# Gated-delta group pipeline: the PSUM bank for the key-norm sums, the waits around it, and the placement of two small steps on ScalarE and VectorE

A Trainium2 kernel in raw Bass, reviewed for correctness before it was run.

## The reference

~~~python
import math
import jax, jax.numpy as jnp
from jax import lax
import numpy as np
D_MODEL = 2048
BATCH = 1
SEQ = 256
DEPTH = 2
DEC_BATCH = 8
DEC_SEQ = 1
PAST_LEN = 2048
PAGE_SIZE = 128
N_A_LAYERS = DEPTH // 2
N_B_LAYERS = DEPTH - N_A_LAYERS
DN_HEAD_DIM = 128
DN_QK_HEADS = D_MODEL // 128
DN_V_HEADS = 2 * DN_QK_HEADS
DN_KEY_DIM = DN_QK_HEADS * DN_HEAD_DIM
DN_VAL_DIM = DN_V_HEADS * DN_HEAD_DIM
DN_CONV_DIM = 2 * DN_KEY_DIM + DN_VAL_DIM
DN_CONV_W = 4
DN_CHUNK = 64
DN_IN_DIM = DN_CONV_DIM + DN_VAL_DIM + 2 * DN_V_HEADS
SWA_HEAD_DIM = 64
SWA_HEADS = D_MODEL // SWA_HEAD_DIM
SWA_KV_HEADS = SWA_HEADS // 8
SWA_GROUP = SWA_HEADS // SWA_KV_HEADS
SWA_Q_DIM = SWA_HEADS * SWA_HEAD_DIM
SWA_KV_DIM = SWA_KV_HEADS * SWA_HEAD_DIM
WINDOW = 128
ATTN_SCALE = SWA_HEAD_DIM ** -0.5
REL_BUCKETS = 32
REL_MAX_DIST = 128
D_FF = -(-8 * D_MODEL // (3 * 256)) * 256
EPS = 1e-6
kernel_name = 'yoco_gated_deltanet_swa_sink_step'
def rms_norm(x, g):
    x32 = x.astype(jnp.float32)
    y = x32 * lax.rsqrt(jnp.mean(x32 * x32, axis=-1, keepdims=True) + EPS)
    return (y * g.astype(jnp.float32)).astype(x.dtype)
def l2_normalize(x):
    x32 = x.astype(jnp.float32)
    return x32 * lax.rsqrt(jnp.sum(x32 * x32, axis=-1, keepdims=True) + EPS)
def swiglu_ffn(h, w_gate_up, w_down):
    gate, up = jnp.split(h @ w_gate_up, 2, axis=-1)
    return (jax.nn.silu(gate) * up) @ w_down
def gated_delta_chunked(q, k, v, g, beta):
    B, L, H, dk = q.shape
    dv = v.shape[-1]
    C = DN_CHUNK
    N = L // C
    def to_chunks(t):
        return jnp.moveaxis(t.reshape((B, N, C, H) + t.shape[3:]), 3, 1)
    q, k, v, g, beta = (to_chunks(t) for t in (q, k, v, g, beta))
    gc = jnp.cumsum(g, axis=-1)
    idx = jnp.arange(C)
    incl = idx[:, None] >= idx[None, :]
    strict = idx[:, None] > idx[None, :]
    diff = gc[..., :, None] - gc[..., None, :]
    decay = jnp.where(incl, jnp.exp(jnp.where(incl, diff, 0.0)), 0.0)
    kb = k * beta[..., None]
    a_mat = jnp.where(strict, jnp.einsum('bhnid,bhnjd->bhnij', kb, k) * decay, 0.0)
    eye = jnp.eye(C, dtype=jnp.float32)
    t_mat = lax.linalg.triangular_solve(a_mat + eye, jnp.broadcast_to(eye, a_mat.shape),
                                        left_side=True, lower=True)
    u = t_mat @ (v * beta[..., None])
    w = t_mat @ (kb * jnp.exp(gc)[..., None])
    intra = jnp.einsum('bhnid,bhnjd->bhnij', q, k) * decay
    g_last = gc[..., -1]
    q_dec = q * jnp.exp(gc)[..., None]
    k_dec = k * jnp.exp(g_last[..., None] - gc)[..., None]
    def chunk_step(S, xs):
        u_n, w_n, q_n, intra_n, k_n, gl_n = xs
        v_new = u_n - w_n @ S
        o_n = q_n @ S + intra_n @ v_new
        S = S * jnp.exp(gl_n)[..., None, None] + jnp.einsum('bhcd,bhce->bhde', k_n, v_new)
        return S, o_n
    xs = tuple(jnp.moveaxis(t, 2, 0) for t in (u, w, q_dec, intra, k_dec, g_last))
    S0 = jnp.zeros((B, H, dk, dv), jnp.float32)
    S, o = lax.scan(chunk_step, S0, xs)
    o = jnp.moveaxis(o, 0, 2).reshape(B, H, L, dv).transpose(0, 2, 1, 3)
    return o, S
def gated_delta_recurrent(q, k, v, g, beta, S0):
    def token_step(S, xs):
        q_t, k_t, v_t, g_t, b_t = xs
        S = S * jnp.exp(g_t)[..., None, None]
        kv_mem = jnp.einsum('bhde,bhd->bhe', S, k_t)
        S = S + jnp.einsum('bhd,bhe->bhde', k_t, (v_t - kv_mem) * b_t[..., None])
        return S, jnp.einsum('bhde,bhd->bhe', S, q_t)
    xs = tuple(jnp.moveaxis(t, 1, 0) for t in (q, k, v, g, beta))
    S, o = lax.scan(token_step, S0, xs)
    return jnp.moveaxis(o, 0, 1), S
def deltanet_mixer(h, conv_prev, S0, w_in, conv_w, a_log, dt_bias, gnorm, w_out):
    B, L, _ = h.shape
    proj = h @ w_in
    o1 = DN_CONV_DIM
    o2 = o1 + DN_VAL_DIM
    o3 = o2 + DN_V_HEADS
    qkv_raw, z, b_raw, a_raw = proj[..., :o1], proj[..., o1:o2], proj[..., o2:o3], proj[..., o3:]
    if conv_prev is None:
        prev = jnp.zeros((B, DN_CONV_W - 1, DN_CONV_DIM), qkv_raw.dtype)
    else:
        prev = conv_prev.astype(qkv_raw.dtype)
    x_ext = jnp.concatenate([prev, qkv_raw], axis=1)
    conv = x_ext[:, 0:L] * conv_w[0]
    for j in range(1, DN_CONV_W):
        conv = conv + x_ext[:, j:j + L] * conv_w[j]
    qkv = jax.nn.silu(conv)
    rep = DN_V_HEADS // DN_QK_HEADS
    q = qkv[..., :DN_KEY_DIM].reshape(B, L, DN_QK_HEADS, DN_HEAD_DIM)
    k = qkv[..., DN_KEY_DIM:2 * DN_KEY_DIM].reshape(B, L, DN_QK_HEADS, DN_HEAD_DIM)
    v = qkv[..., 2 * DN_KEY_DIM:].reshape(B, L, DN_V_HEADS, DN_HEAD_DIM).astype(jnp.float32)
    q = jnp.repeat(l2_normalize(q) * DN_HEAD_DIM ** -0.5, rep, axis=2)
    k = jnp.repeat(l2_normalize(k), rep, axis=2)
    beta = jax.nn.sigmoid(b_raw.astype(jnp.float32))
    g = -jnp.exp(a_log.astype(jnp.float32)) * jax.nn.softplus(a_raw.astype(jnp.float32) + dt_bias.astype(jnp.float32))
    if S0 is None:
        o, S = gated_delta_chunked(q, k, v, g, beta)
    else:
        o, S = gated_delta_recurrent(q, k, v, g, beta, S0.astype(jnp.float32))
    z = z.reshape(B, L, DN_V_HEADS, DN_HEAD_DIM).astype(jnp.float32)
    o = rms_norm(o, gnorm) * jax.nn.silu(z)
    y = o.astype(h.dtype).reshape(B, L, DN_VAL_DIM) @ w_out
    return y, x_ext[:, -(DN_CONV_W - 1):], S
def t5_bucket(dist):
    d = jnp.maximum(dist, 0)
    max_exact = REL_BUCKETS // 2
    large = max_exact + (jnp.log(jnp.maximum(d, max_exact).astype(jnp.float32) / max_exact)
                         / math.log(REL_MAX_DIST / max_exact)
                         * (REL_BUCKETS - max_exact)).astype(jnp.int32)
    return jnp.where(d < max_exact, d, jnp.minimum(large, REL_BUCKETS - 1))
def sink_attention(q, k, v, dist, valid, rel_bias, sinks):
    s = jnp.einsum('...qkgd,...ckd->...kgqc', q, k, preferred_element_type=jnp.float32) * ATTN_SCALE
    bias = jnp.moveaxis(rel_bias[t5_bucket(dist)], -1, 0).reshape((SWA_KV_HEADS, SWA_GROUP) + dist.shape)
    s = jnp.where(valid, s + bias.astype(jnp.float32), -jnp.inf)
    sink = sinks.astype(jnp.float32).reshape(SWA_KV_HEADS, SWA_GROUP)[:, :, None, None]
    m = jnp.maximum(jnp.max(s, axis=-1, keepdims=True), sink)
    p = jnp.exp(s - m)
    p = p / (jnp.sum(p, axis=-1, keepdims=True) + jnp.exp(sink - m))
    return jnp.einsum('...kgqc,...ckd->...qkgd', p.astype(v.dtype), v)
def swa_prompt(q, k, v, rel_bias, sinks):
    B, L = q.shape[:2]
    nb = L // WINDOW
    qb = q.reshape(B, nb, WINDOW, SWA_KV_HEADS, SWA_GROUP, SWA_HEAD_DIM)
    pad = ((0, 0), (WINDOW, 0), (0, 0), (0, 0))
    kp = jnp.pad(k, pad).reshape(B, nb + 1, WINDOW, SWA_KV_HEADS, SWA_HEAD_DIM)
    vp = jnp.pad(v, pad).reshape(B, nb + 1, WINDOW, SWA_KV_HEADS, SWA_HEAD_DIM)
    kb = jnp.concatenate([kp[:, :-1], kp[:, 1:]], axis=2)
    vb = jnp.concatenate([vp[:, :-1], vp[:, 1:]], axis=2)
    qi = jnp.arange(WINDOW)[:, None]
    ci = jnp.arange(2 * WINDOW)[None, :]
    dist = qi + WINDOW - ci
    key_pos = jnp.arange(nb)[:, None, None] * WINDOW - WINDOW + ci
    valid = (dist >= 0) & (dist < WINDOW) & (key_pos >= 0)
    o = sink_attention(qb, kb, vb, dist, valid[:, None, None], rel_bias, sinks)
    return o.reshape(B, L, SWA_Q_DIM)
def swa_sample(q, k_all, v_all, rel_bias, sinks):
    B, T = q.shape[:2]
    Tk = k_all.shape[1]
    qi = jnp.arange(T)[:, None]
    ci = jnp.arange(Tk)[None, :]
    dist = qi + (Tk - T) - ci
    valid = (dist >= 0) & (dist < WINDOW)
    o = sink_attention(q, k_all, v_all, dist, valid, rel_bias, sinks)
    return o.reshape(B, T, SWA_Q_DIM)
def trunk(x, prompt, state_delta, state_conv, cache_k_win, cache_v_win,
          norm_mix, norm_ffn, w_in_a, conv_w_a, a_log, dt_bias, gnorm_a, w_out_a,
          norm_kv, w_kv, w_q_b, w_o_b, sinks, rel_bias, w_gate_up, w_down, norm_final):
    B, L, _ = x.shape
    new_delta, new_conv = [], []
    for i in range(N_A_LAYERS):
        h = rms_norm(x, norm_mix[i])
        y, conv_buf, S = deltanet_mixer(h, None if prompt else state_conv[i],
                                        None if prompt else state_delta[i],
                                        w_in_a[i], conv_w_a[i], a_log[i], dt_bias[i],
                                        gnorm_a[i], w_out_a[i])
        x = x + y
        x = x + swiglu_ffn(rms_norm(x, norm_ffn[i]), w_gate_up[i], w_down[i])
        new_delta.append(S)
        new_conv.append(conv_buf)
    kv = rms_norm(x, norm_kv) @ w_kv
    k_new = kv[..., :SWA_KV_DIM].reshape(B, L, SWA_KV_HEADS, SWA_HEAD_DIM)
    v_new = kv[..., SWA_KV_DIM:].reshape(B, L, SWA_KV_HEADS, SWA_HEAD_DIM)
    if prompt:
        k_all, v_all = k_new, v_new
    else:
        k_all = jnp.concatenate([cache_k_win.astype(k_new.dtype), k_new], axis=1)
        v_all = jnp.concatenate([cache_v_win.astype(v_new.dtype), v_new], axis=1)
    for j in range(N_B_LAYERS):
        i = N_A_LAYERS + j
        h = rms_norm(x, norm_mix[i])
        q = (h @ w_q_b[j]).reshape(B, L, SWA_KV_HEADS, SWA_GROUP, SWA_HEAD_DIM)
        if prompt:
            o = swa_prompt(q, k_all, v_all, rel_bias, sinks[j])
        else:
            o = swa_sample(q, k_all, v_all, rel_bias, sinks[j])
        x = x + o @ w_o_b[j]
        x = x + swiglu_ffn(rms_norm(x, norm_ffn[i]), w_gate_up[i], w_down[i])
    y = rms_norm(x, norm_final)
    return y, jnp.stack(new_delta), jnp.stack(new_conv), k_all[:, -WINDOW:], v_all[:, -WINDOW:]
def setup_inputs(seed: int = 0) -> dict:
    key = jax.random.key(seed)
    ks = jax.random.split(key, 24)
    def nrm(k, shape, scale):
        return jax.random.normal(k, shape, jnp.float32) * scale
    D = D_MODEL
    dt = jnp.exp(jax.random.uniform(ks[11], (N_A_LAYERS, DN_V_HEADS), jnp.float32,
                                    minval=math.log(1e-3), maxval=math.log(1e-1)))
    return {
        'x_prompt': nrm(ks[0], (BATCH, SEQ, D), 1.0),
        'x_sample': nrm(ks[1], (DEC_BATCH, DEC_SEQ, D), 1.0),
        'state_delta': nrm(ks[2], (N_A_LAYERS, DEC_BATCH, DN_V_HEADS, DN_HEAD_DIM, DN_HEAD_DIM), 0.05),
        'state_conv': nrm(ks[3], (N_A_LAYERS, DEC_BATCH, DN_CONV_W - 1, DN_CONV_DIM), 1.0),
        'cache_k_win': nrm(ks[4], (DEC_BATCH, WINDOW, SWA_KV_HEADS, SWA_HEAD_DIM), 1.0),
        'cache_v_win': nrm(ks[5], (DEC_BATCH, WINDOW, SWA_KV_HEADS, SWA_HEAD_DIM), 1.0),
        'norm_mix': 1.0 + nrm(ks[6], (DEPTH, D), 0.05),
        'norm_ffn': 1.0 + nrm(ks[7], (DEPTH, D), 0.05),
        'w_in_a': nrm(ks[8], (N_A_LAYERS, D, DN_IN_DIM), D ** -0.5),
        'conv_w_a': nrm(ks[9], (N_A_LAYERS, DN_CONV_W, DN_CONV_DIM), DN_CONV_W ** -0.5),
        'a_log': jnp.log(jax.random.uniform(ks[10], (N_A_LAYERS, DN_V_HEADS), jnp.float32, minval=1.0, maxval=16.0)),
        'dt_bias': dt + jnp.log(-jnp.expm1(-dt)),
        'gnorm_a': 1.0 + nrm(ks[12], (N_A_LAYERS, DN_HEAD_DIM), 0.05),
        'w_out_a': nrm(ks[13], (N_A_LAYERS, DN_VAL_DIM, D), DN_VAL_DIM ** -0.5),
        'norm_kv': 1.0 + nrm(ks[14], (D,), 0.05),
        'w_kv': nrm(ks[15], (D, 2 * SWA_KV_DIM), D ** -0.5),
        'w_q_b': nrm(ks[16], (N_B_LAYERS, D, SWA_Q_DIM), D ** -0.5),
        'w_o_b': nrm(ks[17], (N_B_LAYERS, SWA_Q_DIM, D), SWA_Q_DIM ** -0.5),
        'sinks': nrm(ks[18], (N_B_LAYERS, SWA_HEADS), 0.5),
        'rel_bias': nrm(ks[19], (REL_BUCKETS, SWA_HEADS), 0.5),
        'w_gate_up': nrm(ks[20], (DEPTH, D, 2 * D_FF), D ** -0.5),
        'w_down': nrm(ks[21], (DEPTH, D_FF, D), D_FF ** -0.5),
        'norm_final': 1.0 + nrm(ks[22], (D,), 0.05),
    }
def reference(x_prompt, x_sample, state_delta, state_conv, cache_k_win, cache_v_win,
              norm_mix, norm_ffn, w_in_a, conv_w_a, a_log, dt_bias, gnorm_a, w_out_a,
              norm_kv, w_kv, w_q_b, w_o_b, sinks, rel_bias, w_gate_up, w_down, norm_final):
    y_prompt, delta_p, conv_p, k_win_p, v_win_p = trunk(
        x_prompt, True, None, None, None, None,
        norm_mix, norm_ffn, w_in_a, conv_w_a, a_log, dt_bias, gnorm_a, w_out_a,
        norm_kv, w_kv, w_q_b, w_o_b, sinks, rel_bias, w_gate_up, w_down, norm_final)
    y_sample, delta_s, conv_s, k_win_s, v_win_s = trunk(
        x_sample, False, state_delta, state_conv, cache_k_win, cache_v_win,
        norm_mix, norm_ffn, w_in_a, conv_w_a, a_log, dt_bias, gnorm_a, w_out_a,
        norm_kv, w_kv, w_q_b, w_o_b, sinks, rel_bias, w_gate_up, w_down, norm_final)
    return (y_prompt, y_sample, delta_p, conv_p, k_win_p, v_win_p, delta_s, conv_s, k_win_s, v_win_s)
_drawn_inputs = setup_inputs
def setup_inputs(seed=0):
    import zlib
    import numpy as np
    out = dict(_drawn_inputs(seed))
    spreads = {}
    factors = {'sinks': 6.522}
    for name, (base, spread) in spreads.items():
        noise = np.random.default_rng([zlib.crc32(name.encode()), seed]).standard_normal(out[name].shape)
        drawn = base * np.exp(spread * noise) if base else spread * noise
        out[name] = __import__('jax').numpy.asarray(drawn.astype(out[name].dtype))
    for name, factor in factors.items():
        out[name] = (out[name] * factor).astype(out[name].dtype)
    return out
~~~

## The kernel before

This version passed the check below.

Parts that the change does not touch are left out, as marked.

~~~python
from contextlib import ExitStack
import concourse.bass as bass
import numpy as np
from concourse import mybir
ALU = mybir.AluOpType
ACT = mybir.ActivationFunctionType
AX = mybir.AxisListType
F32 = mybir.dt.float32
F32R = mybir.dt.float32r
ds = bass.ds
P = 128
HP = P // 2
QP = P // 4
EPS = 1e-6
CHUNK = 128
RAW = 4
ELEMS = 1024
WINDOW = 128
BUCKETS = 32
MASKED = -1e30
NCONST = 4
NHALF = 4
SEL = 8
NSEL = 2 * SEL + 8
# ... lines 25 to 52 left out
def yoco_step(nc, x_prompt, x_sample, state_delta, state_conv, cache_k, cache_v, norm_mix, norm_ffn,
# ... lines 54 to 56 left out
    D = x_prompt.shape[2]
    NP = x_prompt.shape[1]
    NB = x_sample.shape[0]
    T = NP + NB
    KT = D // P
    VH = state_delta.shape[2]
    GROUPS = VH // 2
    CT = conv_w.shape[2] // P
    FF = w_down.shape[1]
    FT = FF // P
    HEADS = sinks.shape[1]
    KV = cache_k.shape[2]
    HD = cache_k.shape[3]
    NBLK = NP // P
    QS = float(P) ** -0.5
    ATT = float(HD) ** -0.5
    assert NB == SEL and NP == 2 * CHUNK and VH == 32 and T * 4 <= 2048
    C_BA = 0
    C_IN = C_BA + 2
    C_OUT = C_IN + 12 * GROUPS
    UNIT = {"out": 2 * KT // 2, "q": 4, "o": KT // 2, "gu": KT // 2, "down": FT // 2, "kv": KT // 2}
    C_GU = [0, 0]
    C_DOWN = [0, 0]
    C_GU[0] = C_OUT + 4 * UNIT["out"]
    C_DOWN[0] = C_GU[0] + (FT // 2) * UNIT["gu"]
    C_KV = C_DOWN[0] + 4 * UNIT["down"]
    C_Q = C_KV + UNIT["kv"]
    C_O = C_Q + 8 * UNIT["q"]
    C_GU[1] = C_O + 4 * UNIT["o"]
    C_DOWN[1] = C_GU[1] + (FT // 2) * UNIT["gu"]
    C_END = C_DOWN[1] + 4 * UNIT["down"]
    SPL = 2
    X_PARTS = ((0, 2), (2, 4), (4, 8), (8, 12), (12, KT))
# ... lines 90 to 96 left out
    x_spill = nc.dram_tensor("x_spill", [P, KT * T], F32, kind="Internal").ap()
    gc_dram = nc.dram_tensor("gc_spread", [VH, NP], F32, kind="Internal").ap()
    bias_rows = nc.dram_tensor("bias_rows", [HEADS, 3 * WINDOW], F32, kind="Internal").ap()
    bias_tiles = nc.dram_tensor("bias_tiles", [HEADS, P, 3 * WINDOW], F32, kind="Internal").ap()
    ctx = ExitStack()
    with ctx:
        def sb(name, shape, dt=F32, stack=ctx):
            return stack.enter_context(nc.sbuf_tensor(name, shape, dt))
        def sem(name):
            return ctx.enter_context(nc.semaphore(name))
        lower = [ctx.enter_context(nc.psum_tensor(f"bank{i}", [P, 512], F32)) for i in range(4)]
        upper = ctx.enter_context(nc.psum_tensor("upper", [P, 4, 512], F32))
        bank = lower + [upper[:, i, :] for i in range(4)]
        B = bank[4:]
# ... lines 111 to 132 left out
        with dl:
# ... lines 134 to 166 left out
            with tail:
# ... lines 168 to 179 left out
                ET = st_("ET", [P, 4, P])
                intraT = st_("intraT", [P, 4, P])
                NT = st_("NT", [P, 4, P])
# ... lines 183 to 403 left out
        d_norm = sem("d_norm")
        d_back = sem("d_back")
        d_pT = sem("d_pT")
        d_o = sem("d_o")
        d_hi = sem("d_hi")
        d_lo = sem("d_lo")
        y_stored = sem("y_stored")
        y_turned = sem("y_turned")
        y_part = sem("y_part")
        y_even = sem("y_even")
        y_odd = sem("y_odd")
        stored = sem("stored")
        def after(eng, s, value):
            if not isinstance(value, int) or value > 0:
                eng.wait_ge(s, value)
        def score(n):
            if n % 3 < 2:
                return scores_sb[:, n % 3, :, :]
            return f_pair[:, :, :].rearrange("p a n -> p (a n)")[:, 0:6 * WINDOW].rearrange("p (h k) -> p h k", h=2)
        def bc(ap, dim, n):
            shape = list(ap.shape)
            return ap.unsqueeze(dim).broadcast_to(shape[:dim] + [n] + shape[dim:])
        def split_hi(act, c):
            q, s = c
            act.wait_ge(w_landed[s], 32 * q + 32)
            after(act, w_used, 4 * q + (s - SPL + 1))
            nc.scalar.activation(w_hi[:, s % SPL, :], w_raw[:, s, :], ACT.Copy).then_inc(hi_ready, 1)
        def split_lo(eng, c):
            q, s = c
            ops = nc.gpsimd if eng is nc.gpsimd else nc.vector
            eng.wait_ge(hi_ready, 4 * q + (s + 1))
            after(eng, w_used, 4 * q + (s - SPL + 1))
            ops.tensor_tensor(w_lo[:, s % SPL, :], w_raw[:, s, :], w_hi[:, s % SPL, :].bitcast(F32),
                                    ALU.subtract).then_inc(lo_ready, 1)
        def tiles(pe, c, tl, part=None, cut=6, ends=None, own=False):
            q, s = c
            high = lambda t: w_hi[:, s % SPL, t * P:(t + 1) * P]
            low = lambda t: w_lo[:, s % SPL, t * P:(t + 1) * P]
            if ends is not None:
                pe.wait_ge(lo_ready, 4 * q + (s + 1))
                for n, (t, bk, xh, xl, first, last) in enumerate(tl):
                    nc.tensor.matmul(bank[bk][:, 0:T], high(t), xh, start=first, stop=False)
                    nc.tensor.matmul(bank[bk][:, 0:T], high(t), xl, start=False, stop=False)
                    m = nc.tensor.matmul(bank[bk][:, 0:T], low(t), xh, start=False, stop=last)
                    if last and n < len(tl) - 1:
                        m.then_inc(ends, 1)
                m.then_inc(w_used, 1)
                return
            if part in (None, 0):
                pe.wait_ge(hi_ready, 4 * q + (s + 1))
            for t, bk, xh, xl, first, last in tl if part is None or own else tl[:cut] if part == 0 else tl[cut:]:
                nc.tensor.matmul(bank[bk][:, 0:T], high(t), xh, start=first, stop=False)
                nc.tensor.matmul(bank[bk][:, 0:T], high(t), xl, start=False, stop=False)
            if own or part != 0:
                pe.wait_ge(lo_ready, 4 * q + (s + 1))
                for t, bk, xh, xl, first, last in tl:
                    m = nc.tensor.matmul(bank[bk][:, 0:T], low(t), xh, start=False, stop=last)
            if part != 0:
                m.then_inc(w_used, 1)
# ... lines 463 to 470 left out
        def rows2(view, k, n, cols):
            return view[:, k:k + n // 2, cols], view[:, k + n // 2:k + n, cols]
        w_in_v = w_in[0].rearrange("(k p) n -> p k n", p=P)
        w_out_v = w_out[0].rearrange("(k p) n -> p k n", p=P)
# ... lines 475 to 479 left out
        U_OUT = 2
        U_GU = [U_OUT + 4, 0]
        U_DOWN = [U_GU[0] + FT // 2, 0]
        U_KV = U_DOWN[0] + 4
        U_Q = U_KV + 1
        U_O = U_Q + 8
        U_GU[1] = U_O + 4
        U_DOWN[1] = U_GU[1] + FT // 2
        U_END = U_DOWN[1] + 4
        STAGE = {"ffn0": 0, "kv": 1, "mix1": 1, "ffn1": 2, "final": 3}
        GAIN = {"ffn0": 2, "kv": 4, "mix1": 1, "ffn1": 3}
        def split_count(which, n):
            return 1 + {"ffn0": n, "mix1": 4 + n if n < 3 else 11, "kv": 7 + n, "ffn1": 12 + n}[which]
        UNITS_SQUARED = [U_OUT, U_DOWN[0], U_O, U_DOWN[1]]
        UNITS_SPLIT = split_count("ffn1", 3)
        YPARTS = 4
        def y_bank(i):
            return bank[(3, 4, 5, 6, 7, 3, 4, 5)[i]]
        COPIES = 16 * 2 * NB
# ... lines 499 to 563 left out
        BEFORE = ["ffn0", "mix1", "ffn1", "final"]
# ... lines 565 to 585 left out
        def pool_after_delta(pool):
            pool.wait_ge(head_done, GROUPS)
            pool.wait_ge(s_stored, 32 * GROUPS)
            pool.wait_ge(prompt_state_stored, 16 * GROUPS)
            pool.wait_ge(st_stored, 128 * GROUPS)
            pool.wait_ge(x_spilled, 16)
            for u in range(4):
# ... lines 593 to 610 left out
        def act_after_delta(act):
            def columns(base, per, k, last=False, done=0):
                for j in range(done, 4 * per):
                    u, slot = divmod(j, per)
# ... lines 615 to 632 left out
            def ffn(l):
                per = UNIT["gu"]
                def once(i, first=False):
                    for j in range(2 * per):
                        split_hi(act, chunk(C_GU[l], 2 * per, i, j + 1))
# ... lines 638 to 655 left out
            for j in range(UNIT["kv"]):
                split_hi(act, chunk(C_KV, RAW, 0, j + 1))
                unit_act(act, 1, 3, j)
                if j == 5:
                    norm_act(act, "kv", 4)
                    act.wait_ge(norm_rstd, 3)
                    nc.scalar.activation(rs_dec[:, :, :], bc(rstd[:, NP:T], 2, QP), ACT.Copy).then_inc(rows_spread, 1)
            def columns_out():
                act.wait_ge(cols_turned, 1)
# ... lines 665 to 805 left out
        def pe_after_delta(pe):
# ... lines 807 to 823 left out
            def ffn(l):
                def once(i, first=False):
                    for j in range(2 * UNIT["gu"]):
                        u, k = j // UNIT["gu"], 2 * (j % UNIT["gu"])
# ... lines 828 to 940 left out
            def decode_back(kv):
                pe.wait_ge(p_add, min(16 * kv + 24, 64))
                pe.wait_ge(d_norm, 3 * kv + 3)
                for k in range(2):
# ... lines 945 to 1058 left out
        def state_out(eng, G):
            eng.wait_ge(outer_dve, 16 * G + 16)
            eng.wait_ge(masks_in_s, 16)
            for h in range(2):
# ... lines 1063 to 1084 left out
        def _(sp):
# ... lines 1086 to 1105 left out
            def cache_over(b):
                for over, cache in ((kwin_s, cache_k), (vwin_s, cache_v)):
                    flat = lambda ap: ap.rearrange("b w k d -> (b w k d)").rearrange("(a c) -> a c", a=16)
                    sp.dma_start(flat(over[ds(b, 1), 0:WINDOW - 1]), flat(cache[ds(b, 1), 1:WINDOW])).then_inc(y_stored, 16)
            def group_weights(g, first=False, second=False, cached=False):
                for j in range(2 if first else 0, 12):
                    c, u, k = first_chunk(j) if first else chunk(C_IN, 12, g, j), j // 4, 4 * (j % 4)
# ... lines 1113 to 1186 left out
            def bias_rows_in(g):
                after(sp, p_add, 8 * (g - 1))
                rows = bias_tiles[4 * g:4 * g + 4, :, :]
                src = bass.AP(rows.tensor, rows.offset + WINDOW - 1,
                              [[3 * WINDOW - 1, P], [P * 3 * WINDOW, 4], [1, 2 * WINDOW]])
                sp.dma_start(bias[:, g % 2, :, :], src).then_inc(bias_in, 16)
            for i in range(8):
                for j in range(4):
# ... lines 1195 to 1212 left out
        def _(pool):
            pool.memset(bias_c[:, 0:1], EPS).then_inc(consts_set, 1)
            pool.memset(bias_c[:, 1:2], EPS * EPS * P).then_inc(consts_set, 1)
            pool.memset(gb_pad[:, :, :], 0.0).then_inc(consts_set, 1)
            pool.dma_start(buckets[:, :], buckets_in).then_inc(at_in, 16)
# ... lines 1218 to 1244 left out
            def first_inverse(G):
                pool.wait_ge(inv_dve, 15 * G + 1)
                pool.tensor_tensor(Um[:, 0:2, :], bc(ident_h, 1, 2), PaT[:, 0:2, :], ALU.subtract).then_inc(um_ready, 1)
                for b in range(2):
                    at, to = slice(HP * b, HP * (b + 1)), slice(HP * (1 - b), HP * (2 - b))
# ... lines 1250 to 1303 left out
        def _(act):
# ... lines 1305 to 1334 left out
            act.wait_ge(masks_in_s, 16)
            nc.scalar.activation(ones_r[:, :], ones, ACT.Copy).then_inc(aux_copied, 1)
            nc.scalar.activation(floor[:, :], incl, ACT.Copy, bias=MASKED, scale=-MASKED).then_inc(aux_copied, 1)
            act.wait_ge(consts_set, 2)
            act.wait_ge(norm_added, 1)
# ... lines 1340 to 1356 left out
            def write_gates(n):
# ... lines 1358 to 1363 left out
                elif n == 1:
                    act.wait_ge(ba_dve, 5)
                    nc.scalar.activation(ba[:, 5, :], ba[:, 4, :], ACT.Exp).then_inc(ba_act, 1)
                    act.wait_ge(ba_act, 4)
                    nc.scalar.activation(ba[:, 5, :], ba[:, 5, :], ACT.Ln, bias=ones[0:VH, 0:1]).then_inc(ba_act, 1)
                elif n == 2:
                    act.wait_ge(ba_pe, 1)
# ... lines 1371 to 1379 left out
                else:
# ... lines 1381 to 1384 left out
                    nc.scalar.activation(tab_eb[:, :, 1], bank[6][:, at + VH:at + 2 * VH], ACT.Copy).then_inc(ba_act, 1)
            def unit_copy(g, u, odd):
                first = isinstance(g, int) and g == 0 and u == 0
                act.wait_ge(w_used, 5 if first else 12 * g + (C_IN + 4 * (u + 1)))
                pair = (odd + u) % 2
                if u == 2:
                    after(act, on_gated, g)
                    for t in range(2):
                        m = nc.scalar.activation(zs[:, t, :], bank[2 * pair + t][:, 0:T], ACT.Copy)
                    m.then_inc(unit_copied, 1)
                    return
                if u == 0:
                    after(act, conv_out, 2 * g)
# ... lines 1398 to 1400 left out
                for t in range(2):
                    m = nc.scalar.activation(craw[:, 2 * u + t, 3:3 + T], bank[2 * pair + t][:, 0:T], ACT.Copy)
                m.then_inc(unit_copied, 1)
                act.wait_ge(unit_copied, 3 * g + (u + 1))
                nc.scalar.activation(crow[:, 2 * u:2 * u + 2, :], craw[:, 2 * u:2 * u + 2, NP:NP + 3 + NB], ACT.Copy)
                if u:
# ... lines 1407 to 1421 left out
            def square_qk(g):
                act.wait_ge(silu_done, 2 * g + 1)
                after(act, qn_ready, g)
                nc.scalar.activation(k_sq[:, :], qk[:, 1, :], ACT.Square).then_inc(sq_ready, 1)
                act.wait_ge(sq_ready, 3 * g + 1)
                nc.scalar.activation(k_hl[:, 0, :], k_sq[:, :], ACT.Copy).then_inc(sq_ready, 1)
            def decode_out(G):
                act.wait_ge(dec_pe, 3 * G + 3)
                nc.scalar.activation(oT[:, :, NP:T], B[1][:, 0:2 * NB].rearrange("p (h b) -> p h b", h=2),
                                     ACT.Copy).then_inc(dec_act, 1)
            def silu_z(G):
                act.wait_ge(unit_copied, 3 * G + 3)
                nc.scalar.activation(zs[:, :, :], zs[:, :, :], ACT.Silu).then_inc(z_done, 1)
            def silu_v(g):
                act.wait_ge(conv_out, 2 * g + 2)
                nc.scalar.activation(vv, vv, ACT.Silu).then_inc(silu_done, 1)
                nc.scalar.preload_act_table_set("natural_log_exp_and_others")
            def early(g, n):
                if n == 15:
                    act.wait_ge(et_pre, 4 * g + 4)
                    nc.scalar.activation(ET[:, :, :], ET[:, :, :], ACT.Exp).then_inc(et_exp, 1)
                elif n == 21:
                    after(act, seq_dve, 7 * g)
                    nc.scalar.activation(egR[:, :, :], gcb[:, :, P:2 * P], ACT.Exp).then_inc(et_exp, 1)
                    nc.scalar.activation(sc_e[:, :], ET[:, :, P - 1], ACT.Copy).then_inc(et_exp, 1)
                elif n == 22:
                    act.wait_ge(ss_ready, g + 1)
                    nc.scalar.activation(k_sq[:, :], B[0][:, 0:T], ACT.Ln, bias=bias_c[:, 0:1]).then_inc(rn_ln, 1)
                    act.wait_ge(rn_ln, g + 1)
                    nc.scalar.activation(k_sq[:, :], k_sq[:, :], ACT.Exp, scale=-0.5).then_inc(rn_ready, 1)
            def tail_hi(G):
                act.wait_ge(on_gated, G + 1)
                nc.scalar.activation(o_hi[:, ds(2 * G, 2), :], oT[:, :, :], ACT.Copy).then_inc(on_hi, 1)
            def step(G, n):
                if n == 1:
                    act.wait_ge(v_turned, G + 1)
                    nc.scalar.activation(vtok[:, :, :, :], B[3][:, :], ACT.Copy).then_inc(v_copied, 1)
                    act.wait_ge(st_turned, G + 1)
                    after(act, st_stored, 128 * G)
                    nc.scalar.activation(strow[:, :], B[0][0:4 * (3 + NB), 0:P], ACT.Copy).then_inc(st_copied, 1)
                elif n == 2:
                    act.wait_ge(k_turned, G + 1)
                    nc.scalar.activation(ktok[:, :, :], B[1][:, 0:2 * P], ACT.Copy).then_inc(k_copied, 1)
# ... lines 1465 to 1467 left out
                elif n == 5:
                    act.wait_ge(inv_pe, 12 * G + 2)
                    nc.scalar.activation(twos(Pa), pair23, ACT.Copy).then_inc(inv_act, 1)
                    act.wait_ge(inv_pe, 12 * G + 3)
                    nc.scalar.activation(twos(Um), pair01, ACT.Copy).then_inc(inv_act, 1)
                elif n == 6:
                    act.wait_ge(inv_pe, 12 * G + 5)
                    nc.scalar.activation(twos(Um), pair01, ACT.Copy).then_inc(inv_act, 1)
                elif n == 7:
                    act.wait_ge(inv_pe, 12 * G + 6)
                    nc.scalar.activation(twos(Um), pair23, ACT.Copy).then_inc(inv_act, 1)
                    for b in range(2):
                        at, to = slice(HP * b, HP * (b + 1)), slice(HP * (1 - b), HP * (2 - b))
                        m = nc.scalar.activation(Us[to, :, :], pair23[at, 1, :].rearrange("p (m n) -> p m n", m=2), ACT.Copy)
                    m.then_inc(inv_act, 1)
                elif n == 12:
                    act.wait_ge(inv_pe, 12 * G + 9)
                    for b in range(2):
                        at = slice(HP * b, HP * (b + 1))
                        m = nc.scalar.activation(UF[at, :, at], Um[at, :, :], ACT.Copy)
                    m.then_inc(inv_act, 1)
                elif n == 13:
                    act.wait_ge(inv_dve, 15 * G + 13)
                    nc.scalar.activation(Um[0:HP, 0:2, :], UF[HP:P, 0:2, HP:P], ACT.Copy).then_inc(inv_act, 1)
                    after(act, on_added, G)
                    nc.scalar.activation(q_sq[:, :], qk[:, 0, :], ACT.Square, scale=float(P * EPS ** 0.5)).then_inc(q_sq_ready, 1)
                elif n == 14:
                    act.wait_ge(inv_pe, 12 * G + 12)
                    for b in range(2):
                        m = nc.scalar.activation(UF[0:HP, 2 * b:2 * b + 2, HP:P],
                                                 B[0][HP * b:HP * (b + 1), 0:P].rearrange("p (m n) -> p m n", m=2),
# ... lines 1499 to 1514 left out
                elif n == 20:
                    act.wait_ge(seq_act, 2 * G + 2)
                    act.wait_ge(dec_act, 3 * G + 3)
                    after(act, on_scaled, G)
                    nc.scalar.activation(sqn[:, :, :], oT[:, :, :], ACT.Square).then_inc(on_sq, 1)
                elif n == 23:
                    act.wait_ge(on_ss, G + 1)
                    for i in range(2):
                        nc.scalar.activation(sqn[:, i, :], B[i][:, 0:T], ACT.Ln, bias=bias_c[:, 1:2],
                                             scale=1.0 / P).then_inc(on_ln, 1)
                    act.wait_ge(on_ln, 2 * G + 2)
                    nc.scalar.activation(sqn[:, :, :], sqn[:, :, :], ACT.Exp, scale=-0.5).then_inc(on_rn, 1)
            def turn(g, G, last, odd):
                for j in range(12):
# ... lines 1529 to 1531 left out
                    if g is not None and j in (4, 8):
                        unit_copy(g, j // 4 - 1, odd)
                    for n in (2 * j, 2 * j + 1):
                        if G is not None and n not in (4, 16):
                            step(G, n)
                        if n == 18 and g is not None:
                            silu_qk(g, G)
                        elif n == 19:
                            if G is not None:
                                silu_z(G)
                                decode_out(G)
                            if g is not None:
                                square_qk(g)
                        elif n == 20:
                            if g is not None:
                                silu_v(g)
                            else:
                                nc.scalar.preload_act_table_set("natural_log_exp_and_others")
                        if g is not None:
                            early(g, n)
                        if n == 0 and g is None:
                            unit_copy(G, 2, 1 - odd)
                            tail_hi(last)
                        elif n == 0:
                            if last is not None:
                                tail_hi(last)
                            if G is not None:
                                unit_copy(G, 2, 1 - odd)
            def first_turn():
                split_hi(act, first_chunk(4))
                unit_copy(0, 0, 0)
                for j in range(4, 12):
                    split_hi(act, first_chunk(j + 1) if j < 11 else chunk(C_IN, 12, 1, 0))
                    if j == 4:
                        write_gates(0)
                    elif j == 5:
                        write_gates(1)
                    elif j == 7:
                        write_gates(2)
                        unit_copy(0, 1, 0)
                    elif j == 8:
                        write_gates(3)
                    elif j == 9:
                        write_gates(4)
                        silu_qk(0, None)
                        square_qk(0)
                    elif j == 10:
                        silu_v(0)
                    elif j == 11:
                        early(0, 22)
                        early(0, 15)
                        act.wait_ge(et_exp, 1)
                        early(0, 21)
            first_turn()
            turn(1, 0, None, 1)
            with act.Fori(0, GROUPS // 2 - 1) as i:
                for odd in range(2):
                    turn(2 * i + (2 + odd), 2 * i + (1 + odd), 2 * i + odd, odd)
            turn(None, GROUPS - 1, GROUPS - 2, 0)
            split_hi(act, chunk(C_OUT, RAW, 0, 13))
            split_hi(act, chunk(C_OUT, RAW, 0, 14))
            tail_hi(GROUPS - 1)
            act_after_delta(act)
        @block.tensor
        def _(pe):
            pe.wait_ge(ident_in, 32)
            nc.tensor.transpose(bank[6][:, 0:P], x_rows_d[:, :], ident).then_inc(x_turned, 1)
            for t in range(KT):
# ... lines 1600 to 1671 left out
            def step(G, n):
# ... lines 1673 to 1800 left out
                elif n == 19:
                    pe.wait_ge(seq_dve, 7 * G + 5)
                    pe.wait_ge(qdec_ready, G + 1)
                    for h in range(2):
                        out = B[2][:, h * NP + P:(h + 1) * NP]
                        nc.tensor.matmul(out, S1[:, h, :], qdec[:, h, :], start=True, stop=False)
                        m = nc.tensor.matmul(out, vn[:, h, :], intraT[:, 2 * h + 1, :], start=False, stop=True)
                    m.then_inc(seq_pe, 1)
                    pe.wait_ge(seq_dve, 7 * G + 6)
# ... lines 1810 to 1816 left out
                elif n == 21:
                    pe.wait_ge(dec_dve, 9 * G + 9)
                    pe.wait_ge(seq_act, 2 * G + 2)
                    pe.wait_ge(dec_act, 3 * G + 3)
                    pe.wait_ge(seq_dve, 7 * G + 7)
                    for r in range(2):
                        for c in range(4):
                            at = slice(32 * c, 32 * c + 32)
                            m = nc.tensor.matmul(B[c][:, r * 2 * P:(r + 1) * 2 * P], kmask[at, r, :], dec_dr[at, :, :],
                                                 start=True, stop=True, tile_position=(32 * c, 0))
                            if r:
                                m.then_inc(outer_pe, 1)
                elif n == 23:
                    pe.wait_ge(outer_dve, 16 * G + 8)
                    pe.wait_ge(on_sq, G + 1)
                    pe.wait_ge(rn_ln, min(G + 1, GROUPS - 1) + 1)
                    pe.wait_ge(on_added, G + 1)
                    for i in range(2):
                        m = nc.tensor.matmul(B[i][:, 0:T], ones, sqn[:, i, :], start=True, stop=True)
                    m.then_inc(on_ss, 1)
            def early(g, G):
                pe.wait_ge(sq_ready, 3 * g + 3)
                if G is None:
                    pe.wait_ge(aux_copied, 3)
                if G is not None:
                    pe.wait_ge(outer_dve, 16 * G + 4)
                nc.tensor.matmul(B[0][:, 0:T], ones_r[:, :], k_hl[:, 0, :], start=True, stop=False)
                nc.tensor.matmul(B[0][:, 0:T], ones_r[:, :], k_hl[:, 1, :], start=False, stop=True
                                 ).then_inc(ss_ready, 1)
            def turn(g, G):
                for j in range(12):
                    u, k = j // 4, 4 * (j % 4)
                    if g is not None and j == 11:
                        early(g, G)
                    if G is not None:
                        step(G, 2 * j)
                    if g is None:
                        pe.wait_ge(head_done, j + 1)
                        tl = [(4 * kk + n, n, o_hi[:, 2 * j + kk, :], o_lo[:, 2 * j + kk, :], j + kk == 0, False)
                              for h in range(2) for kk in range(2) for n in (2 * h, 2 * h + 1)]
                        c = chunk(C_OUT, RAW, 0, j)
                    else:
                        if j % 4 == 0:
                            after(pe, unit_copied, 3 * g + u - 1)
                        pair = 2 * ((3 * g + u) % 2)
                        tl = [(2 * kk + n if u else 4 * n + kk, pair + n, h_hi[:, k + kk, :], h_lo[:, k + kk, :],
                               k + kk == 0, k + kk == KT - 1) for kk in range(4) for n in range(2)]
                        c = chunk(C_IN, 12, g, j)
                    cut = 4 if g is None and j == 0 else 6
                    tiles(pe, c, tl, 0, cut)
                    if G is not None:
                        step(G, 2 * j + 1)
                    if g is None and j == 0:
                        pe.wait_ge(unit_copied, 3 * GROUPS)
                    tiles(pe, c, tl, 1, cut)
            def first_turn():
                for j in range(12):
                    u, k, c = j // 4, 4 * (j % 4), first_chunk(j)
                    if j == 4:
                        pe.wait_ge(prev_copied, 2)
                    elif j == 8:
                        pe.wait_ge(unit_copied, 1)
                    if 7 <= j < 10:
                        write_gates(j - 7)
# ... lines 1881 to 1893 left out
                pe.wait_ge(ba_act, 13)
                early(0, None)
            first_turn()
            for g in range(1, GROUPS):
                turn(g, g - 1)
            turn(None, GROUPS - 1)
            pe_after_delta(pe)
        @block.vector
        def _(dve):
# ... lines 1903 to 1943 left out
            def write_gates(n):
# ... lines 1945 to 1955 left out
                elif n == 1:
# ... lines 1957 to 1961 left out
                    eye = ident[0:VH, 0:VH].unsqueeze(2).broadcast_to([VH, VH, NB])
                    tt(dexp[:, :, :], bc(ba[:, 6, NP:T], 1, VH), eye, ALU.mult).then_inc(ba_dve, 1)
                    dve.wait_ge(consts_set, 3)
                    for q_, src in ((0, 6), (1, 1)):
# ... lines 1966 to 1974 left out
            def conv(g, u, k):
# ... lines 1976 to 1983 left out
                stt(cacc[:, t, 0:n], craw[:, t, j:j + n], convw[:, ds(g, 1), t, j], cacc[:, t, 0:n], ALU.mult, ALU.add
                    ).then_inc(conv_out if k == 7 else conv_step, 1)
            def early(g, n):
                if 10 <= n < 14:
                    m_ = n - 10
# ... lines 1989 to 2000 left out
                    stt(ET[:, m_, :], gcb[:, h, c * P:(c + 1) * P], sc_g[:, m_:m_ + 1], floor[:, :], ALU.subtract,
                        ALU.min).then_inc(et_pre, 1)
                elif n == 19:
                    dve.wait_ge(sq_ready, 3 * g + 2)
                    tt(k_hl[:, 1, :], k_sq[:, :], k_hl[:, 0, :].bitcast(F32), ALU.subtract).then_inc(sq_ready, 1)
                elif n == 22:
                    dve.wait_ge(rn_ready, g + 1)
                    tt(qk[:, 1, :], qk[:, 1, :], k_sq[:, :], ALU.mult).then_inc(qn_ready, 1)
                elif n == 23:
                    dve.wait_ge(bst_ready, g + 1)
# ... lines 2011 to 2024 left out
            def step(G, n):
# ... lines 2026 to 2042 left out
                elif n == 3:
                    tt(hc(intraT[:, :, :]), pairs(0), hc(ET[:, :, :]), ALU.mult).then_inc(intra_ready, 1)
                    dve.wait_ge(qn_ready, G + 1)
                    dve.wait_ge(et_exp, 3 * G + 3)
                    tt(qdec[:, :, :], bc(qk[:, 0, P:2 * P], 1, 2), egR[:, :, :], ALU.mult).then_inc(qdec_ready, 1)
                elif 4 <= n <= 13 and n != 9:
                    got = lambda k: dve.wait_ge(inv_pe, 12 * G + k)
                    own = lambda k: dve.wait_ge(inv_dve, 15 * G + k)
                    turned = lambda dst, src: nc.vector.transpose(dst[:, :, :], src[:, :, :]).then_inc(inv_dve, 1)
                    plus = lambda dst, src: tt(dst[:, :, :], src[:, :, :], bc(ident_h, 1, 4), ALU.add).then_inc(inv_dve, 1)
                    a2 = lambda ap: ap.rearrange("p (a m) n -> p a m n", a=2)
                    b2 = lambda ap: ap.rearrange("p a (m n) -> p a m n", m=2)
# ... lines 2055 to 2130 left out
                        ).then_inc(dec_dve, 1)
                    dve.wait_ge(seq_pe, 7 * G + 7)
                    after(dve, prompt_state_stored, 16 * G)
                    for h in range(2):
                        m = stt(S2[:, h, :], S1[:, h, :], egR[:, h, P - 1:P], B[3][:, h * P:(h + 1) * P],
                                ALU.mult, ALU.add)
                    m.then_inc(seq_dve, 1)
                elif n in (21, 22, 23):
                    for c in ((0, 1), (2,), (3,))[n - 21]:
                        dve.wait_ge(outer_pe, 4 * G + (c + 1))
                        for r in range(2):
                            for h in range(2):
                                b, at = 4 * r + c, (2 * r + h) * P
                                stt(s_dec[:, h, b, :], s_dec[:, h, b, :], sc_eg[:, h, b:b + 1], B[c][:, at:at + P],
                                    ALU.mult, ALU.add).then_inc(outer_dve, 1)
                    if n == 21:
                        dve.wait_ge(on_sq, G + 1)
                        dve.wait_ge(q_sq_ready, G + 1)
                        tt(sqn[:, :, :], sqn[:, :, :], bc(q_sq[:, :], 1, 2), ALU.add).then_inc(on_added, 1)
            CONV_QK = {8: (2,), 9: (3,), 10: (4,), 11: (5,), 13: (6, 7)}
            CONV = {16: (2, 3), 17: (4, 5), 18: (6,), 19: (7,)}
            def turn(g, G, last):
                for j in range(12):
                    for n in (2 * j, 2 * j + 1):
                        if n < 2 and last is not None:
                            tail(last, n)
                        if n == 22:
                            split_lo(dve, chunk(C_IN, 12, g, j + 1) if g is not None else chunk(C_OUT, RAW, 0, j + 1))
                        if G is not None:
                            step(G, n)
                        if n % 2 == 0 and n < 22:
                            split_lo(dve, chunk(C_IN, 12, g, j + 1) if g is not None else chunk(C_OUT, RAW, 0, j + 1))
                        if g is not None:
                            for k in CONV_QK.get(n, ()):
# ... lines 2165 to 2167 left out
                            for m in {12: (), 13: (12, 13)}.get(n, (n,)):
                                early(g, m)
            def first_turn():
                split_lo(dve, first_chunk(4))
                for j in range(4, 12):
# ... lines 2173 to 2185 left out
                    elif j == 10:
                        write_gates(2)
                        for n in (19, 10, 11, 12, 13):
                            early(0, n)
                    else:
                        for n in (22, 23):
                            early(0, n)
            first_turn()
            turn(1, 0, None)
            with dve.Fori(2, GROUPS) as g:
                turn(g, g - 1, g - 2)
            turn(None, GROUPS - 1, GROUPS - 2)
            split_lo(dve, chunk(C_OUT, RAW, 0, 13))
            tail(GROUPS - 1, 0)
            split_lo(dve, chunk(C_OUT, RAW, 0, 14))
            tail(GROUPS - 1, 1)
            def add_unit(base, per, u):
                dve.wait_ge(w_used, base + per * (u + 1))
# ... lines 2204 to 2206 left out
                m.then_inc(u_read, 1)
            def add_columns(base, per, k, last=False, done=0):
                for j in range(done, 4 * per):
                    u, slot = divmod(j, per)
# ... lines 2211 to 2250 left out
            def ffn(l):
                per = UNIT["gu"]
                def once(i, first=False):
                    for j in range(2 * per):
                        if j == 0 and not first:
# ... lines 2256 to 2278 left out
                add_columns(C_DOWN[l], UNIT["down"], 2 * l + 1, last=l == 1)
            dve.wait_ge(head_done, GROUPS)
            nc.vector.memset(dec_sel[:, 0, :], 0.0).then_inc(u_read, 1)
            nc.vector.memset(dec_sel[:, 1, :], 0.0).then_inc(u_read, 1)
# ... lines 2283 to 2351 left out
            def decode_normalise(kv):
# ... lines 2353 to 2356 left out
                dve.wait_ge(d_norm, 3 * kv + 2)
                tt(sdc[:, :, :], sdc[:, :, :], bc(dstat[:, 4, :], 2, WINDOW), ALU.mult).then_inc(d_norm, 1)
            def decode_lo(kv):
                dve.wait_ge(d_hi, kv + 1)
# ... lines 2361 to 2425 left out
_INS = ["x_prompt", "x_sample", "state_delta", "state_conv", "cache_k_win", "cache_v_win", "norm_mix", "norm_ffn",
        "w_in_a", "conv_w_a", "a_log", "dt_bias", "gnorm_a", "w_out_a", "norm_kv", "w_kv", "w_q_b", "w_o_b",
        "sinks", "rel_bias", "w_gate_up", "w_down", "norm_final"]
def kernel(**inputs):
# ... lines 2430 to 2435 left out
    for name, a in given:
        arrays[f"in_{name}_dram"] = a
        args.append(nc.dram_tensor(f"in_{name}_dram", a.shape, mybir.dt.from_np(a.dtype), kind="ExternalInput").ap())
# ... lines 2439 to 2444 left out
    for i, shape in enumerate(outs):
        args.append(nc.dram_tensor(f"out_{i}_dram", tuple(shape), F32, kind="ExternalOutput").ap())
# ... lines 2447 to 2450 left out
~~~

## The change

The key sum of squares for the next head group used to be built in `B[0]`, which the decode outer products also use, so TensorE had to wait for VectorE and ScalarE at the end of each turn. The change builds it in the projection bank pair that lies idle while unit 2 accumulates. The waits on `outer_dve` in `early` and on `rn_ln` in step 23 then go, and `rn_ln` is waited for where the next group reuses the bank. The addition that feeds `on_added` and the copy of the diagonal blocks into `UF` are also issued a little sooner.

~~~diff
--- before.py
+++ after.py
@@ -415,8 +415,10 @@
         stored = sem("stored")
         def after(eng, s, value):
             if not isinstance(value, int) or value > 0:
                 eng.wait_ge(s, value)
+        def idle_bank(odd):
+            return bank[2 * (1 - odd)]
         def score(n):
             if n % 3 < 2:
                 return scores_sb[:, n % 3, :, :]
             return f_pair[:, :, :].rearrange("p a n -> p (a n)")[:, 0:6 * WINDOW].rearrange("p (h k) -> p h k", h=2)
@@ -1435,9 +1437,9 @@
             def silu_v(g):
                 act.wait_ge(conv_out, 2 * g + 2)
                 nc.scalar.activation(vv, vv, ACT.Silu).then_inc(silu_done, 1)
                 nc.scalar.preload_act_table_set("natural_log_exp_and_others")
-            def early(g, n):
+            def early(g, n, odd):
                 if n == 15:
                     act.wait_ge(et_pre, 4 * g + 4)
                     nc.scalar.activation(ET[:, :, :], ET[:, :, :], ACT.Exp).then_inc(et_exp, 1)
                 elif n == 21:
@@ -1445,9 +1447,9 @@
                     nc.scalar.activation(egR[:, :, :], gcb[:, :, P:2 * P], ACT.Exp).then_inc(et_exp, 1)
                     nc.scalar.activation(sc_e[:, :], ET[:, :, P - 1], ACT.Copy).then_inc(et_exp, 1)
                 elif n == 22:
                     act.wait_ge(ss_ready, g + 1)
-                    nc.scalar.activation(k_sq[:, :], B[0][:, 0:T], ACT.Ln, bias=bias_c[:, 0:1]).then_inc(rn_ln, 1)
+                    nc.scalar.activation(k_sq[:, :], idle_bank(odd)[:, 0:T], ACT.Ln, bias=bias_c[:, 0:1]).then_inc(rn_ln, 1)
                     act.wait_ge(rn_ln, g + 1)
                     nc.scalar.activation(k_sq[:, :], k_sq[:, :], ACT.Exp, scale=-0.5).then_inc(rn_ready, 1)
             def tail_hi(G):
                 act.wait_ge(on_gated, G + 1)
@@ -1479,9 +1481,9 @@
                     for b in range(2):
                         at, to = slice(HP * b, HP * (b + 1)), slice(HP * (1 - b), HP * (2 - b))
                         m = nc.scalar.activation(Us[to, :, :], pair23[at, 1, :].rearrange("p (m n) -> p m n", m=2), ACT.Copy)
                     m.then_inc(inv_act, 1)
-                elif n == 12:
+                elif n == 11:
                     act.wait_ge(inv_pe, 12 * G + 9)
                     for b in range(2):
                         at = slice(HP * b, HP * (b + 1))
                         m = nc.scalar.activation(UF[at, :, at], Um[at, :, :], ACT.Copy)
@@ -1547,9 +1549,9 @@
                                 silu_v(g)
                             else:
                                 nc.scalar.preload_act_table_set("natural_log_exp_and_others")
                         if g is not None:
-                            early(g, n)
+                            early(g, n, odd)
                         if n == 0 and g is None:
                             unit_copy(G, 2, 1 - odd)
                             tail_hi(last)
                         elif n == 0:
@@ -1577,12 +1579,12 @@
                         square_qk(0)
                     elif j == 10:
                         silu_v(0)
                     elif j == 11:
-                        early(0, 22)
-                        early(0, 15)
+                        early(0, 22, 0)
+                        early(0, 15, 0)
                         act.wait_ge(et_exp, 1)
-                        early(0, 21)
+                        early(0, 21, 0)
             first_turn()
             turn(1, 0, None, 1)
             with act.Fori(0, GROUPS // 2 - 1) as i:
                 for odd in range(2):
@@ -1828,22 +1830,20 @@
                                 m.then_inc(outer_pe, 1)
                 elif n == 23:
                     pe.wait_ge(outer_dve, 16 * G + 8)
                     pe.wait_ge(on_sq, G + 1)
-                    pe.wait_ge(rn_ln, min(G + 1, GROUPS - 1) + 1)
                     pe.wait_ge(on_added, G + 1)
                     for i in range(2):
                         m = nc.tensor.matmul(B[i][:, 0:T], ones, sqn[:, i, :], start=True, stop=True)
                     m.then_inc(on_ss, 1)
             def early(g, G):
                 pe.wait_ge(sq_ready, 3 * g + 3)
                 if G is None:
                     pe.wait_ge(aux_copied, 3)
-                if G is not None:
-                    pe.wait_ge(outer_dve, 16 * G + 4)
-                nc.tensor.matmul(B[0][:, 0:T], ones_r[:, :], k_hl[:, 0, :], start=True, stop=False)
-                nc.tensor.matmul(B[0][:, 0:T], ones_r[:, :], k_hl[:, 1, :], start=False, stop=True
-                                 ).then_inc(ss_ready, 1)
+                pe.wait_ge(unit_copied, 3 * g + 2)
+                sums = idle_bank(g % 2)[:, 0:T]
+                nc.tensor.matmul(sums, ones_r[:, :], k_hl[:, 0, :], start=True, stop=False)
+                nc.tensor.matmul(sums, ones_r[:, :], k_hl[:, 1, :], start=False, stop=True).then_inc(ss_ready, 1)
             def turn(g, G):
                 for j in range(12):
                     u, k = j // 4, 4 * (j % 4)
                     if g is not None and j == 11:
@@ -1855,8 +1855,10 @@
                         tl = [(4 * kk + n, n, o_hi[:, 2 * j + kk, :], o_lo[:, 2 * j + kk, :], j + kk == 0, False)
                               for h in range(2) for kk in range(2) for n in (2 * h, 2 * h + 1)]
                         c = chunk(C_OUT, RAW, 0, j)
                     else:
+                        if j == 0:
+                            pe.wait_ge(rn_ln, g)
                         if j % 4 == 0:
                             after(pe, unit_copied, 3 * g + u - 1)
                         pair = 2 * ((3 * g + u) % 2)
                         tl = [(2 * kk + n if u else 4 * n + kk, pair + n, h_hi[:, k + kk, :], h_lo[:, k + kk, :],
@@ -2142,12 +2144,12 @@
                             for h in range(2):
                                 b, at = 4 * r + c, (2 * r + h) * P
                                 stt(s_dec[:, h, b, :], s_dec[:, h, b, :], sc_eg[:, h, b:b + 1], B[c][:, at:at + P],
                                     ALU.mult, ALU.add).then_inc(outer_dve, 1)
-                    if n == 21:
-                        dve.wait_ge(on_sq, G + 1)
-                        dve.wait_ge(q_sq_ready, G + 1)
-                        tt(sqn[:, :, :], sqn[:, :, :], bc(q_sq[:, :], 1, 2), ALU.add).then_inc(on_added, 1)
+                        if c == 0:
+                            dve.wait_ge(on_sq, G + 1)
+                            dve.wait_ge(q_sq_ready, G + 1)
+                            tt(sqn[:, :, :], sqn[:, :, :], bc(q_sq[:, :], 1, 2), ALU.add).then_inc(on_added, 1)
             CONV_QK = {8: (2,), 9: (3,), 10: (4,), 11: (5,), 13: (6, 7)}
             CONV = {16: (2, 3), 17: (4, 5), 18: (6,), 19: (7,)}
             def turn(g, G, last):
                 for j in range(12):
~~~

## The check

The check is the build for the chip, then a run in the instruction-level simulator with its race detector on. The run must end, and the outputs must be finite and agree with the reference within bounds. The ways it can end:

A. it passes
B. a data race: two accesses to the same memory (SBUF, PSUM or DRAM) that nothing orders, a PSUM bank conflict among them
C. a semaphore race: a wait that different increments can meet, or an increment or clear that is not ordered with a wait and can change what the wait sees
D. deadlock or hang: instructions wait on each other for ever, whether the build finds the cycle, the simulator stops, or the run times out
E. NaN or inf turns up in an output or on the way
F. wrong values: finite, but they differ from the reference by more than the check allows
G. a read of memory that was never written or still holds another tile's data, or an access out of bounds
H. the build refuses the kernel: no space, an operand or instruction that the hardware rules do not allow, or a check of the builder such as low-precision accumulation
I. the chip stops the program with an error

## The review, before the run

**Which bank.** TensorE's unit u of group g uses `pair = 2 * ((3 * g + u) % 2)`.
- Odd g: units 0, 1, 2 use banks 2-3, 0-1, 2-3. At j=11 the idle bank is 0, and `idle_bank(1)` is `bank[0]`.
- Even g: units 0, 1, 2 use banks 0-1, 2-3, 0-1. `idle_bank(0)` is `bank[2]`.
- ScalarE passes `odd`: 0 in the first turn, 1 in `turn(1, 0, None, 1)`. In the loop g = 2i+2+odd, so the parities agree on both engines.

**Write into the idle bank.** Its last content is unit 1 of g, read by `unit_copy(g, 1)`. `unit_copied` rises three per group, so `pe.wait_ge(unit_copied, 3 * g + 2)` is exactly that copy. For g=0 it is 2, reached at ScalarE's j=7. The copy needs only unit 1's weights, so no cycle forms.

**Accumulation bits.** The PSUM page of the Trainium skill says a first matmul clears the bits of its whole bank. No group is open in the idle bank, and the next unit there begins with `start=first`.

**Reuse after Ln.** Unit 0 of g+1 lands in the same pair. `pe.wait_ge(rn_ln, g)` at j=0 of turn g covers the Ln of g-1, since `rn_ln` rises once per group. ScalarE reaches that Ln without needing TensorE's next tiles.

**The last turn.** This is the place to trust least. `turn(None, 15)` takes the other branch and has no `rn_ln` wait. Group 15's sums are in bank 0, and the first four tiles of j=0 (`cut` = 4) write banks 0 and 1.
- `head_done >= 1` is old.
- `hi_ready` and `lo_ready` for that chunk come from j=11 of turn 15, before the Ln.
- `unit_copied, 3*GROUPS` comes only after these tiles.

Order must therefore come from `step(15, 0)`, which runs first and is not shown. Each likely PSUM target there closes the gap:
- `B[0]` or `B[1]` must wait for group 14's `on_ln` reads, which ScalarE issues at n=23, after the Ln at n=22.
- `B[3]` must wait for `outer_dve` 240. VectorE gets there only after `early(15, 22)`, which waited for `rn_ready` 16.
- A product with normalised keys must wait for `qn_ready` 16.

So the Ln is ordered first unless step 0 is empty. An empty step 0 would leave a write-after-read race on bank 0.

**B[0] and B[1] in step 23.** `early` no longer writes `B[0]`, so dropping `rn_ln` is right. The outer products are still covered by `outer_dve, 16 * G + 8`: four increments for c=0 and four for c=1.

**VectorE n=21.** `if c == 0` is true only at n=21, so `on_added` still rises once per group. `on_sq` comes from ScalarE n=20, and it needs `seq_act`, `dec_act` and an earlier group's `on_scaled`, none of which follows the c=1 update. No cycle.

**ScalarE n=12 to 11.** The order of `inv_act` increments is unchanged, and the wait `inv_pe, 12 * G + 9` stays. The only work it overtakes is `split_hi` of chunk 7. VectorE's `split_lo` of chunk 7 follows `step(G, 12)`, so a cycle through VectorE's steps needs `inv_pe` 9 to depend on VectorE's step 13. With ScalarE at `inv_pe` 6 by n=7 and 12 by n=14, that is unlikely. No other `n == 11` branch is visible on ScalarE.

**k_hl and k_sq.** `sq_ready, 3 * g + 3` precedes the matmuls, Ln waits for `ss_ready`, and the next `square_qk` waits for `qn_ready`. Safe.

**Numerics, shapes, semaphores.** Same operands, same `[P, T]` fp32 output in one bank, same table functions. `rn_ln` and `unit_copied` are raised by ScalarE alone in the code shown.

Chances: A 74, B 16, C 1, D 4, E 1, F 2, G 1, H 1, I 0.

Forecast: A

## The result

The version failed with a data race.

~~~text
PsumBankConflict: PSUM bank conflict (core 0): PE WRITE(bank0) and the earlier Activation READ(bank0) both use PSUM bank 0, partitions 0-31, and nothing orders them: the earlier instruction is Activation instruction #1004 and engine PE is only synchronized with Activation instructions through #1003. Two engines may not access one 2048-byte PSUM bank within the same 32-partition quadrant at the same time, reads included and whether or not their bytes overlap (here partitions 0-127 on Activation and 0-127 on PE): the bank is one single-ported RAM per partition and the hardware does not arbitrate. On trn2 the NEFF runs to completion and NRT reports TRAINIUM_NC_ERROR_TYPE_PSUM_COLLISION (NRT_EXEC_COMPLETED_WITH_ERR, code 1004), a colliding read can return corrupted data and a colliding Activation or DVE write is mostly dropped; measured for every pairing of a PE write, an Activation read or write and a DVE read or write in one block, clean across quadrants and across banks. Order the two with a semaphore wait, or put them on different banks. (neuron-cc's scheduler fences such pairs, in a pass concourse does not run; Tile serializes the accesses to each PSUM bank.)
Prior Instruction I-4406 : ACT Activation wait:S[ss_ready]>=R[Activation_tmp_4403] out=[dt.float32@k_sq_set:[[264, 128], [1, 264]]] in=[dt.float32@bank0_set:[[512, 128], [1, 264]], dt.float32@bias_c_set:[[2, 128], [1, 1]], 1, 0] func=ActivationFunctionType.Ln  update:S[rn_ln]++1
Current Instruction I-14344 :  PE Matmult wait:S[hi_ready]>=195 out=[dt.float32@bank0_set:[[512, 128], [1, 264]]] in=[dt.float32r@o_hi_set:[[8448, 128], [1, 264]], dt.float32r@w_hi_set:[[2048, 128], [1, 128]]] start_tensor_calc=True stop_tensor_calc=False tile_size=(128, 128) tile_position=(0, 0) 
~~~

## The repair

A later version passed the same check. Against the failing version:

~~~diff
--- before.py
+++ after.py
@@ -1846,18 +1846,20 @@
             def turn(g, G):
                 for j in range(12):
                     u, k = j // 4, 4 * (j % 4)
                     if g is not None and j == 11:
                         early(g, G)
                     if G is not None:
                         step(G, 2 * j)
                     if g is None:
                         pe.wait_ge(head_done, j + 1)
+                        if j == 0:
+                            pe.wait_ge(rn_ln, GROUPS)
                         tl = [(4 * kk + n, n, o_hi[:, 2 * j + kk, :], o_lo[:, 2 * j + kk, :], j + kk == 0, False)
                               for h in range(2) for kk in range(2) for n in (2 * h, 2 * h + 1)]
                         c = chunk(C_OUT, RAW, 0, j)
                     else:
                         if j == 0:
                             pe.wait_ge(rn_ln, g)
                         if j % 4 == 0:
                             after(pe, unit_copied, 3 * g + u - 1)
                         pair = 2 * ((3 * g + u) % 2)
~~~

## Why

**Where the two instructions sit.** `GROUPS = VH // 2` is 16, so `C_OUT` is 2 + 12 × 16 = 194. `tiles` waits for `hi_ready` at the chunk number plus one. The tool's `S[hi_ready]>=195` is therefore chunk 194, which is j=0 of `turn(None, GROUPS - 1)`. The first entry of that turn's `tl` has n=0 and `first` true, so it writes `bank[0]` with `start=True`. That matches the matmul in the message, which reads `o_hi` and writes bank 0.

The earlier instruction is the `Ln` into `k_sq` in ScalarE's `early`. It reads `idle_bank(odd)`, and bank 0 means `odd` is 1. Its wait value is a register, so it lies inside the `Fori`. The loop's last trip is i=6, and odd=1 there gives g=15.

Only group 15 can be exposed. `rn_ln` rises once per group, and `pe.wait_ge(rn_ln, g)` at j=0 of turn 15 already covers the `Ln` of groups 0 to 14.

**How the order was lost.** The order of events is:
- TensorE at j=11 of turn 15 writes group 15's sums into bank 0 and raises `ss_ready`.
- ScalarE reads them with `Ln` and raises `rn_ln` to 16.
- TensorE enters the last turn and writes bank 0 after `step(15, 0)`, `head_done >= 1` and `hi_ready >= 195`.

None of the visible waits on TensorE's side reaches the `Ln`. The run shows that `step(15, 0)` does not reach it either. The next visible wait that would is `pe.wait_ge(unit_copied, 3 * GROUPS)`, because ScalarE makes that copy after the `Ln`. It stands after `tiles(pe, c, tl, 0, cut)`, so the two of the first four tiles that write bank 0 are exposed.

The version before had two protections. The sums lay in `B[0]`, away from banks 0 to 3. Step 23 also waited for `min(G + 1, GROUPS - 1) + 1`. With G=14, in turn 15, that is `rn_ln >= 16`. The change deleted this wait and put `rn_ln >= g` only in the `else` branch, so the values 1 to 15 are waited for and 16 is not.

**The repair.** It adds `pe.wait_ge(rn_ln, GROUPS)` at j=0 in the `g is None` branch, before the tiles. The count reaches 16 only when group 15's `Ln` has completed: one in the first turn, one in `turn(1, ...)`, and 14 in the loop. This cures the fault, because it orders the read before the write and does not merely hide it. It adds no cycle, since ScalarE reaches that `Ln` without any tile of the last turn, and the repaired version passed.

The new `on_added` placement, ScalarE's move from n=12 to n=11, the `unit_copied` wait in `early` and the parity of `idle_bank` are unchanged by the repair. They are not at fault, though the parity is what puts group 15's sums in bank 0. Restoring the old step-23 wait should also order the pair (not run).

**Not settled.** The lines of `step(15, 0)` are not printed, so it may be empty or may wait only on older events. Instruction #1003 is not identified. The `split_hi` that raises `hi_ready` to 195 fits the place just before the `Ln`, but the lines that issue it are left out.

## On a chip

It can do harm. The PSUM page of the Trainium skill says that a TensorE write meeting a ScalarE read in one bank and quadrant is not arbitrated, ends with status 1004 and can give the reader wrong data. By the code, a matmul with `start=True` that lands before the `Ln` would also replace group 15's key sums; whether the two meet in time on a chip was not run.

## The review in hindsight

The review found the exact place: it said the last turn "has no `rn_ln` wait", that group 15's sums are in bank 0, and that `unit_copied` comes after the first four tiles. It then closed the gap with "Each likely PSUM target there closes the gap" and "So the Ln is ordered first unless step 0 is empty". That credited `step(15, 0)` with an order that no printed line gives. It also left out a case: a step that is not empty but waits only on older events.

The printed code was enough to distrust this. The deleted line `pe.wait_ge(rn_ln, min(G + 1, GROUPS - 1) + 1)` gives 16 at G=14, so it had been the visible guarantee that group 15's `Ln` came before the last turn. The review judged the deletion only for `B[0]` and `B[1]` ("dropping `rn_ln` is right") and did not ask what else that wait ordered now that the sums had moved to bank 0. The new waits cover 1 to 15 and the old one went up to 16. That missing value was evidence in the diff for B, against a guess about lines that were not printed.

## What to carry to other kernels

When a buffer moves to another PSUM bank, list every later writer of the new bank, including the drain turn after a pipelined loop, and find for each the wait that follows the last read. When a wait is deleted and replaced, compare the values the old and new waits reach over all turns; here 16 was lost because the new wait stood in one branch only. A wait placed after the first few writes does not protect those writes.
